# A change to a kernel

A Trainium2 kernel in Tile. Each change is traced through the code before it is run; then its result is given, and at the end why.

## The inputs

From the reference program:

~~~python
D_MODEL = 1024
BATCH = 1
SEQ = 1024
DEPTH = 2
N_MIXERS = 4
ALPHA = (2 * DEPTH) ** 0.25
BETA = (8 * DEPTH) ** -0.25
LN_EPS = 1e-5
ML_HEADS = 4
ML_DV = D_MODEL // ML_HEADS
ML_DK = ML_DV // 2
ML_CHUNK = 64
ML_IN = 2 * ML_HEADS * ML_DK + 2 * D_MODEL + 4 * ML_HEADS
GLA_HEADS = 4
GLA_DK = D_MODEL // 2 // GLA_HEADS
GLA_DV = D_MODEL // GLA_HEADS
GLA_RANK = 16
GLA_TAU = 16.0
GLA_CHUNK = 32
GLA_IN = 2 * GLA_HEADS * GLA_DK + 2 * D_MODEL + 2 * GLA_RANK
LRU_WIDTH = D_MODEL
LRU_BLOCKS = 4
LRU_BW = LRU_WIDTH // LRU_BLOCKS
CONV_WIDTH = 4
LRU_C = 8.0
LRU_IN = 2 * LRU_WIDTH
MLA_HEADS = 8
MLA_NOPE = 128
MLA_ROPE = 64
MLA_DV = 128
MLA_Q_RANK = 384
MLA_KV_RANK = 256
MLA_IN = MLA_Q_RANK + MLA_KV_RANK + MLA_ROPE
ROPE_THETA = 10000.0
Q_BLOCK = 128
N_EXPERTS = 16
EXPERT_FF = 1024
CAPACITY_FACTOR = 2
N_MLSTM = (DEPTH - 0 + N_MIXERS - 1) // N_MIXERS
N_GLA = (DEPTH - 1 + N_MIXERS - 1) // N_MIXERS
N_LRU = (DEPTH - 2 + N_MIXERS - 1) // N_MIXERS
~~~

The reference program's inputs, by name, type and shape:

~~~text
x: float32 [1, 1024, 1024]
positions: int32 [1, 1024]
mlstm_w_in: float32 [1, 1024, 3088]
mlstm_gate_b: float32 [1, 2, 2, 4]
mlstm_norm_g: float32 [1, 1024]
mlstm_w_out: float32 [1, 1024, 1024]
gla_w_in: float32 [1, 1024, 3104]
gla_gate_w: float32 [1, 2, 16, 512]
gla_gate_b: float32 [1, 2, 512]
gla_norm_g: float32 [1, 1024]
gla_w_out: float32 [1, 1024, 1024]
lru_w_in: float32 [0, 1024, 2048]
lru_conv_w: float32 [0, 4, 1024]
lru_conv_b: float32 [0, 1024]
lru_gate_a_w: float32 [0, 2, 4, 256, 256]
lru_gate_a_b: float32 [0, 2, 1024]
lru_gate_x_w: float32 [0, 2, 4, 256, 256]
lru_gate_x_b: float32 [0, 2, 1024]
lru_lambda: float32 [0, 2, 1024]
lru_w_out: float32 [0, 1024, 1024]
mla_w_in: float32 [0, 1024, 704]
mla_q_norm_g: float32 [0, 384]
mla_kv_norm_g: float32 [0, 256]
mla_w_uq: float32 [0, 384, 1536]
mla_w_ukv: float32 [0, 256, 2048]
mla_w_out: float32 [0, 1024, 1024]
moe_router: float32 [2, 1024, 16]
moe_w_gate: float32 [2, 16, 1024, 1024]
moe_w_up: float32 [2, 16, 1024, 1024]
moe_w_down: float32 [2, 16, 1024, 1024]
ln_g: float32 [2, 2, 1024]
ln_b: float32 [2, 2, 1024]
~~~

## The kernel

This version passes the check below. Parts that the changes do not touch are left out, as marked.

~~~python
import math
from contextlib import ExitStack
import numpy as np
import concourse.bass as bass
import concourse.tile as tile
from concourse import mybir
F32 = mybir.dt.float32
F32R = mybir.dt.float32r
BF = mybir.dt.bfloat16
I32 = mybir.dt.int32
U16 = mybir.dt.uint16
AF = mybir.ActivationFunctionType
ALU = mybir.AluOpType
AX = mybir.AxisListType
PSUM = bass.MemoryType.PSUM
DRAM = bass.MemoryType.DRAM
D = 1024
S = 1024
P = 128
NB = S // P
KC = D // P
NP = 2
H = 4
DK = 128
DV = 256
E = 16
CAP = 128
ALPHA = 4.0 ** 0.25
EPS = 1e-5
EPS2 = EPS / ALPHA ** 2
BIG = -1.0e30
class Trunk:
    def __init__(self, ctx, tc, a, out):
        self.ctx, self.tc, self.nc = ctx, tc, tc.nc
        self.a, self.out = a, out
    def split(self, hi, lo, src, eng=None):
        return [self.nc.scalar.activation(hi, src, AF.Copy).ins,
                (eng or self.nc.vector).tensor_sub(lo, src, hi.bitcast(F32)).ins]
    def mm(self, out, l, r, start, stop):
        return self.nc.tensor.matmul(out, l, r, start=start, stop=stop).ins
    def rsqrt(self, pool, out, var, n, eps=EPS):
        nc = self.nc
        v, t, y = (pool.tile([P, n], F32, name=f"rs_{c}{n}", bufs=2) for c in "vty")
# ... lines 44 to 54 left out
    def rsqrt_log(self, pool, out, var, scale, eps):
        nc = self.nc
        v, t, y = (pool.tile([P, 1], F32, name=f"rl_{c}", bufs=2) for c in "vty")
        nc.scalar.activation(t, var, AF.Ln, bias=self.eps[eps], scale=scale)
        nc.scalar.activation(y, t, AF.Exp, scale=-0.5)
        def newton():
            nc.vector.tensor_scalar(v, var, -0.5 * scale, -0.5 * eps, op0=ALU.mult, op1=ALU.add)
            nc.vector.scalar_tensor_tensor(t, y, v, y, op0=ALU.mult, op1=ALU.mult)
            nc.vector.scalar_tensor_tensor(out, t, 1.5, y, op0=ALU.add, op1=ALU.mult)
        return newton
    def consts(self):
        nc = self.nc
        cp = tp = self.cp
        jp = self.yp.tile([P, P], I32, name="y", bufs=6)
        nc.gpsimd.iota(jp, pattern=[[1, P]], base=0, channel_multiplier=-1)
        self.ident = cp.tile([P, P], F32, name="ident")
# ... lines 71 to 73 left out
        for d, (bad, ok) in enumerate(((ALU.is_lt, ALU.is_ge), (ALU.is_gt, ALU.is_le))):
            m = self.mp.tile([P, P], F32, name=f"bigm{d}")
            nc.vector.tensor_scalar(m, jp, 0.0, BIG, op0=bad, op1=ALU.mult)
            self.bigm.append(m)
            m = cp.tile([P, P], F32, name=f"onem{d}")
            nc.vector.tensor_scalar(m, jp, 0.0, None, op0=ok)
            self.onem.append(m)
        self.tri = cp.tile([P, P], BF, name="tri")
        nc.vector.tensor_scalar(self.tri, jp, 0.0, None, op0=ALU.is_ge)
        self.fold = cp.tile([2 * E, E], F32, name="fold")
        nc.vector.tensor_add(self.fold, self.ident[0:2 * E, 0:E], self.ident[0:2 * E, E:2 * E])
        self.slots = cp.tile([P, P], BF, name="slots")
        nc.gpsimd.iota(self.slots, pattern=[[1, P]], base=0, channel_multiplier=0,
                       allow_small_or_imprecise_dtypes=True)
        pi = tp.tile([P, 1], I32, name="pi")
        nc.gpsimd.iota(pi, pattern=[[0, 1]], base=0, channel_multiplier=1)
        self.pcol = cp.tile([P, 1], F32, name="pcol")
        nc.vector.tensor_copy(self.pcol, pi)
        y = lambda dt=F32: self.yp.tile([P, P], dt, name="y", bufs=6)
# ... lines 93 to 97 left out
        j0 = tp.tile([P, 1], F32, name="j0")
        nc.vector.tensor_scalar(j0, self.pcol, 15.5, None, op0=ALU.is_le)
        nc.vector.tensor_copy(jf, j16)
        self.M = cp.tile([P, P], BF, name="M")
# ... lines 102 to 104 left out
        for i, v in enumerate((EPS, EPS2)):
            self.eps[v] = cp.tile([P, 1], F32, name=f"eps{i}")
            nc.vector.memset(self.eps[v], v)
        j8 = tp.tile([P, 1], F32, name="j8")
        nc.vector.tensor_scalar(j8, j0, -8.0, 8.0, op0=ALU.mult, op1=ALU.add)
        nc.vector.tensor_scalar(same, same, j8, None, op0=ALU.mult)
        self.G = cp.tile([P, P], BF, name="G")
        nc.vector.scalar_tensor_tensor(self.G, low, -7.0, same, op0=ALU.mult, op1=ALU.add)
        self.jv = cp.tile([P, 2], BF, name="jv")
        for i, v in enumerate((4096.0, -0.125)):
            nc.vector.tensor_scalar(self.jv[:, i:i + 1], j0, v, None, op0=ALU.mult)
        nc.vector.tensor_scalar(pi, pi, 4, None, op0=ALU.logical_shift_right)
        self.c0 = cp.tile([P, 1], F32, name="c0")
        nc.vector.tensor_scalar(self.c0, pi, 4096.0, None, op0=ALU.mult)
    def pool(self, name, space=None, side=None):
        kw = dict(name=name, bufs=1)
        if space is not None:
            kw["space"] = space
        if side is not None:
            kw["side"] = side
        if space != DRAM:
            kw["reuse_waits"] = "tile"
        return self.tc.tile_pool(**kw)
    def pt(self, shape=(P, 4, P)):
        return self.pst.tile(list(shape), F32, name="pt", bufs=2)
    def bank(self, n=512):
        if self.po is None:
            return self.psp.tile([P, n], F32, name="pp", bufs=self.pps)
        self.nbank += 1
        return self.po.tile([P, n], F32, name="pq" if self.nbank % 4 > 1 else "po", bufs=2)
    def panel(self, w, c0):
        nc = self.nc
        raw = self.wp.tile([P, KC, P], F32, name="wraw", bufs=2)
        nc.sync.dma_start(raw, w[:, c0:c0 + P].rearrange("(c p) n -> p c n", p=P))
        hi = self.wp.tile([P, KC, P], F32R, name="whi", bufs=3)
        lo = self.wp.tile([P, KC, P], F32R, name="wlo", bufs=3)
        self.split(hi, lo, raw)
        return hi, lo
    def gate_panel(self, w):
        nc = self.nc
        raw = self.wp.tile([P, KC, P], F32, name="wraw", bufs=2)[:, :, 0:16]
        nc.sync.dma_start(raw, w.rearrange("(c p) n -> p c n", p=P))
        hi = self.wp.tile([P, KC, P], F32R, name="whi", bufs=3)
        lo = self.wp.tile([P, KC, P], F32R, name="wlo", bufs=3)
        nc.vector.memset(hi.bitcast(F32), 0.0)
        nc.gpsimd.memset(lo.bitcast(F32), 0.0)
        v = lambda x: x.rearrange("p c (g n) -> p c g n", g=4)
        self.split(v(hi)[:, :, :, 0:4], v(lo)[:, :, :, 0:4], v(raw))
        return hi, lo
    def proj_T(self, pan, use, parts=((0, 512), (512, 1024))):
        for (a, b), ps in zip(parts, self.product_T(pan, parts)):
            use(slice(a, b), ps)
    def product_T(self, pan, parts=((0, 512), (512, 1024))):
        hi, lo = pan
        ps = [self.bank(b - a) for a, b in parts]
        xh, xl = self.xh, self.xl
        for c in range(KC):
            for (l, r, k) in ((hi, xh, 0), (lo, xh, 1), (hi, xl, 2)):
                for f, (a, b) in enumerate(parts):
                    self.mm(ps[f], l[:, c, :], r[c][:, a:b],
                            start=(c == 0 and k == 0), stop=(c == KC - 1 and k == 2))
        return ps
    def panel_v(self, w, h, eng=None):
        parts = []
        c0 = 1024 + h * DV
        for u in range(2):
            raw = self.wp.tile([P, 4, DV], F32, name="wraw", bufs=2)
            self.nc.sync.dma_start(raw, w[u * 512:(u + 1) * 512, c0:c0 + DV].rearrange("(c p) n -> p c n", p=P))
            hi = self.wp.tile([P, 4, DV], F32R, name="whi", bufs=3)
            lo = self.wp.tile([P, 4, DV], F32R, name="wlo", bufs=3)
            self.split(hi, lo, raw, eng)
            parts.append((hi, lo))
        return parts
    def proj_v(self, parts, tb, v):
        ps = self.psp.tile([P, DV], F32, name="pp", bufs=self.pps)
        t = slice(tb * P, (tb + 1) * P)
        for c in range(KC):
            hi, lo = parts[c // 4]
            xh, xl = self.xh[c][:, t], self.xl[c][:, t]
            self.mm(ps, xh, hi[:, c % 4, :], start=(c == 0), stop=False)
            self.mm(ps, xh, lo[:, c % 4, :], start=False, stop=False)
            self.mm(ps, xl, hi[:, c % 4, :], start=False, stop=(c == KC - 1))
        self.split(v[0][:, tb, :DV], v[1][:, tb, :DV], ps)
    def new_v(self, l):
        w = DV if l else DV + 2
        v = [self.mp.tile([P, NB, w], F32R, name=n, bufs=1) for n in ("vh", "vl")]
        if l == 0:
            self.nc.gpsimd.memset(v[0][:, :, DV:].bitcast(F32), 1.0)
            self.nc.gpsimd.memset(v[1][:, :, DV:].bitcast(F32), 0.0)
        return v
    def v_head(self, w, h, l):
        pv = self.panel_v(w, h)
        v = self.new_v(l)
        for tb in range(NB):
            self.proj_v(pv, tb, v)
        return v
    def chunk_parts(self, src, n, scale=None):
        nc = self.nc
        hi = self.mp.tile([P, P], F32R, name=n + "h", bufs=self.ahead + 1)
        lo = self.mp.tile([P, P], F32R, name=n + "l", bufs=self.ahead + 1)
        if scale is None:
            self.split(hi, lo, src)
        else:
            nc.scalar.activation(hi, src, AF.Copy, scale=scale)
            nc.vector.scalar_tensor_tensor(lo, src, scale, hi.bitcast(F32), op0=ALU.mult, op1=ALU.subtract)
        return hi, lo
    def chunk_loop(self, parts, step):
        todo = [(i, d) for i in range(NB) for d in range(2)]
        ready = []
        for n, (i, d) in enumerate(todo):
            while len(ready) <= self.ahead and n + len(ready) < len(todo):
                ready.append(parts(*todo[n + len(ready)]))
            step(i, d, ready.pop(0))
    def mm3(self, out, a, b, start, stop):
        self.mm(out, a[0], b[0], start, False)
        self.mm(out, a[0], b[1], False, False)
        self.mm(out, a[1], b[0], False, stop)
    def qk_head(self, w, h, pq=None):
        nc = self.nc
        q = self.mp.tile([P, S], F32, name="qT", bufs=self.qkv_bufs)
        k = self.mp.tile([P, S], F32, name="kT", bufs=self.qkv_bufs)
        self.proj_T(pq or self.panel(w, h * DK), lambda u, ps: nc.scalar.activation(
            q[:, u], ps, AF.Copy, scale=DK ** -0.5))
        self.proj_T(self.panel(w, 512 + h * DK), lambda u, ps: nc.scalar.activation(k[:, u], ps, AF.Copy))
        return q, k
    def head_stats(self, hs, mv, c):
        st = self.mp.tile([P, 6], F32, name="hn_st", bufs=4)
        self.nc.vector.bn_stats(st, hs[:, c, :])
        self.nc.vector.bn_aggr(mv[:, c, :], st)
    def head_norm(self, h, hs, mv):
        nc = self.nc
        sp = self.mp
        rs = sp.tile([P, NB], F32, name="hn_rs", bufs=2)
        self.rsqrt(sp, rs, mv[:, :, 1], NB)
        for tb in range(NB):
            nc.vector.tensor_scalar(hs[:, tb, :], hs[:, tb, :], mv[:, tb, 0:1], rs[:, tb:tb + 1],
                                    op0=ALU.subtract, op1=ALU.mult)
        y = [self.yp.tile([P, S], F32, name="y", bufs=6) if h < 3 else
             self.yp.tile([P, S], F32, name=f"rb{b}", bufs=1) for b in range(2)]
# ... lines 244 to 254 left out
    def gate_panels(self, w, h):
        return [self.panel(w, 2048 + h * DV + b * P) for b in range(2)]
    def gate_apply(self, c, silu, products):
        nc = self.nc
        for f, ps in enumerate(products):
            u = self.ys[c][:, f * 512:(f + 1) * 512]
            t = self.wp.tile([P, 512], F32, name="th", bufs=1)
            nc.scalar.activation(t, ps, AF.Tanh, scale=0.5)
            if silu:
                nc.vector.scalar_tensor_tensor(t, t, 1.0, ps, op0=ALU.add, op1=ALU.mult)
                nc.vector.tensor_mul(u, u, t)
            else:
                nc.vector.scalar_tensor_tensor(u, t, 1.0, u, op0=ALU.add, op1=ALU.mult)
    def gate_out(self, w, h, silu):
        for b in range(2):
            self.gate_apply(2 * h + b, silu, self.product_T(self.panel(w, 2048 + h * DV + b * P)))
    def mlstm_rows(self, pan, gb):
        nc = self.nc
        mp = self.mp
        T = lambda: self.yp.tile([P, S], F32, name="y", bufs=6)
        bias = mp.tile([P, 1], F32, name="gbias")
        nc.sync.dma_start(bias, gb)
        G = T()
        self.proj_T(pan, lambda u, ps: nc.scalar.activation(G[:, u], ps, AF.Identity, bias=bias))
        mk = self.yp.tile([P, S], BF, name="y", bufs=6)[0:36]
# ... lines 280 to 282 left out
        F, B, M, W = T()[0:36], T()[0:36], T()[0:36], T()[0:36]
        I = G[0:36]
# ... lines 285 to 295 left out
        U, R = I, B
        nc.vector.tensor_sub(U, I, B)
        nc.vector.tensor_sub(R, B, M)
        MP = mp.tile([36, NB], F32, name="MP")
        RE = mp.tile([36, NB], F32, name="RE")
# ... lines 301 to 307 left out
        self.rw = self.dp.tile([2, 2 * H, S], F32, name="rw")
        def store(i, x):
            for d in range(2):
                nc.sync.dma_start(self.rw[i, d * H:(d + 1) * H, :], x[32 * d:32 * d + H])
# ... lines 312 to 315 left out
        WS = F
        nc.vector.tensor_add(c3(WS), c3(U), bc(RE))
        nc.scalar.activation(WS, WS, AF.Exp)
        nc.scalar.activation(M, M, AF.Exp, scale=-1.0)
        yield
        self.cols = []
        for x, n in ((U, "ucol"), (WS, "wscol"), (M, "flcol")):
# ... lines 323 to 325 left out
            col = mp.tile([P, NB, 36], F32, name=n)
            nc.vector.tensor_copy(col, ps)
            self.cols.append(col)
    def mlstm_mix(self, h, q, k, v):
# ... lines 330 to 332 left out
        hs = sp.tile([P, NB, DV], F32, name="hs")
        mv = sp.tile([P, NB, 2], F32, name="hn_mv", bufs=2)
        pr, qw, wc = [], [], []
        for d in range(2):
            r = self.yp.tile([P, S], F32, name=f"rb{d}", bufs=1)
            nc.sync.dma_start(r, self.rw[0, d * H + h:d * H + h + 1, :].to_broadcast([P, S]))
            w = sp.tile([P, S], F32, name=f"wb{d}", bufs=1)
            nc.sync.dma_start(w, self.rw[1, d * H + h:d * H + h + 1, :].to_broadcast([P, S]))
            e = sp.tile([P, NB], F32, name=f"wc{d}", bufs=2)
# ... lines 342 to 357 left out
        C = [sp.tile([P, DV + 2], F32, name=f"C{d}", bufs=1) for d in range(2)]
        Cp = [None, None]
        def parts(i, d):
            c = i if d == 0 else NB - 1 - i
            t = slice(c * P, (c + 1) * P)
            x = {"p": self.chunk_parts(pr[d][:, t], "p")}
            if i:
                x["q"] = self.chunk_parts(qw[d][:, t], "q")
            if i < NB - 1:
                kt = self.pt((P, P))
                nc.tensor.transpose(kt, k[:, t], self.ident)
                x["k"] = self.chunk_parts(kt, "k", wscol[:, c, 32 * d + h:32 * d + h + 1])
            return x
        def step(i, d, x):
# ... lines 372 to 375 left out
            if i < NB - 1:
                kv = self.psn.tile([P, DV + 2], F32, name="pn", bufs=3)
# ... lines 378 to 382 left out
                Cp[d] = [sp.tile([P, DV + 2], F32R, name=f"C{n}{d}", bufs=2) for n in "hl"]
                self.split(*Cp[d], C[d])
            num = self.psn.tile([P, DV + 2], F32, name="pn", bufs=3)
# ... lines 386 to 388 left out
            den = sp.tile([P, 2], F32, name="den", bufs=4)
# ... lines 390 to 400 left out
    def gla_gates(self, w_glr, gw, gb):
# ... lines 402 to 404 left out
        self.la = self.dp.tile([2 * H, DK, S], F32, name="la") if self.general else {}
        gl = self.yp.tile([P, S], F32R, name="y", bufs=6) if self.general else \
            self.mp.tile([P, S], F32R, name="gl")
        wg = self.mp.tile([P, KC, P], F32, name="qT", bufs=self.qkv_bufs)
        nc.gpsimd.dma_start(wg, w_glr.rearrange("(c p) n -> p c n", p=P))
        def weights(j, eng):
            raw = self.mp.tile([P, 2, P], F32, name="gr")
            eng.dma_start(raw, gw.rearrange("p (d h n) -> p d h n", d=2, h=H)[:, :, j])
            W = self.mp.tile([P, 2, P], F32R, name="gw")
            nc.gpsimd.tensor_copy(W, raw)
            nc.gpsimd.tensor_sub(W[32:64], raw[32:64], W[32:64].bitcast(F32))
            return W
        W = weights(0, nc.gpsimd)
        B = self.mp.tile([P, 2 * H], F32, name="gb")
        nc.gpsimd.dma_start(B, gb)
        yield
        pan = self.wp.tile([P, KC, P], F32R, name="whi", bufs=3)
        nc.scalar.activation(pan, wg, AF.Copy)
        nc.vector.tensor_sub(pan[:, :, 96:], wg[:, :, 96:], pan[:, :, 96:].bitcast(F32))
        for i in range(4):
            yield
            u = slice(i * 256, i * 256 + 256)
            ps = self.bank(256)
            for c in range(KC):
                for x in (self.xh, self.xl):
                    self.mm(ps, pan[:, c, :], x[c][:, u], c == 0 and x is self.xh, c == KC - 1 and x is self.xl)
            nc.scalar.activation(gl[:, u], ps, AF.Copy)
            nc.vector.tensor_sub(gl[64:96, u], ps[64:96], gl[64:96, u].bitcast(F32))
        yield
        for i in range(2 * H):
            g = i % 2 * H + i // 2
            if i % 2 == 0:
                yield
            if self.general:
                z, t = (self.yp.tile([P, S], F32, name="y", bufs=6) for _ in range(2))
            else:
                z, t = self.stage(i % 2), self.stage(2 + i % 2)
            for f in range(2):
                u = slice(f * 512, (f + 1) * 512)
                ps = self.psp.tile([P, 512], F32, name="pp", bufs=self.pps)
# ... lines 445 to 454 left out
            if i % 2 and i < 7:
                W = weights(i // 2 + 1, nc.sync)
    def masked_add(self, pr, ps, mask):
        nc = self.nc
        for i in range(0, 4, 2):
            tm = self.mp.tile([P, 2, P], F32, name="prt", bufs=1)
            nc.vector.tensor_mul(tm, ps[:, i:i + 2], mask[:, None, :].to_broadcast([P, 2, P]))
            nc.vector.tensor_add(pr[:, i:i + 2], pr[:, i:i + 2], tm)
    def scores(self, k, q, f):
        ps = self.pt()
        for i in range(4):
            t = slice((f * 4 + i) * P, (f * 4 + i + 1) * P)
            self.mm(ps[:, i, :], k[:, t], q[:, t], True, True)
        return ps
    def gla_fast(self, h, q, k):
# ... lines 470 to 472 left out
        for d in range(2):
            g = d * H + h
            la = self.la.pop(g)
            B = sp.tile([P, S], F32, name=f"wb{d}", bufs=1)
# ... lines 477 to 491 left out
        for f in range(2):
            pr = sp.tile([P, 4, P], F32, name="pr", bufs=2)
# ... lines 494 to 502 left out
    def gla_general(self, h, q, k):
# ... lines 504 to 506 left out
        prs = [sp.tile([P, 4, P], F32, name="pr", bufs=2) for f in range(2)]
# ... lines 508 to 512 left out
        for d in range(2):
            Q = self.yp.tile([P, S], F32, name=f"rb{d}", bufs=1)
            K = sp.tile([P, S], F32, name=f"wb{d}", bufs=1)
            T = sp.tile([P, S], F32, name="gT", bufs=1)
# ... lines 517 to 520 left out
            for lev in range(7):
# ... lines 522 to 533 left out
                T2 = sp.tile([P, m], F32, name=f"gT{lev}", bufs=2 if lev == 6 else 1)
                nc.vector.tensor_mul(T2, w[:, :, 0], w[:, :, 1])
                T = T2
# ... lines 537 to 540 left out
    def level_masks(self):
        nc = self.nc
        sp = self.mp
        self.lmask = [sp.tile([P, 7, P], BF, name=f"lmask{d}") for d in range(2)]
        x = self.yp.tile([P, P], I32, name="y", bufs=6)
        y = self.yp.tile([P, P], I32, name="y", bufs=6)
        z = self.yp.tile([P, P], F32, name="y", bufs=6)
# ... lines 548 to 555 left out
    def gla_mix(self, h, q, k, v):
        nc = self.nc
        sp = self.mp
        hs = sp.tile([P, NB, DV], F32, name="hs")
        mv = sp.tile([P, NB, 2], F32, name="hn_mv", bufs=2)
        general = self.general
        qd, kd, gd, prs = (self.gla_general if general else self.gla_fast)(h, q, k)
        C = [sp.tile([P, DV], F32, name=f"C{d}", bufs=1) for d in range(2)]
# ... lines 564 to 577 left out
        def step(i, d, x):
# ... lines 579 to 581 left out
            if i < NB - 1:
                kv = self.psn.tile([P, DV], F32, name="pn", bufs=2)
                self.mm3(kv, x["k"], vc, True, True)
                Cp[d] = [sp.tile([P, DV], F32R, name=f"C{n}", bufs=3) for n in "hl"]
# ... lines 586 to 598 left out
            if first or i:
                o = self.psn.tile([P, DV], F32, name="pn", bufs=2)
                if first:
                    self.mm3(o, x["p"], vc, True, i == 0)
                if i:
                    self.mm3(o, x["q"], old, not first, True)
            if first:
                nc.vector.tensor_copy(hs[:, c, :], o)
# ... lines 607 to 611 left out
    def mixer(self, l, general=False):
# ... lines 613 to 619 left out
        with self.pool("mp", side="right") as self.mp, ExitStack() as ps:
            def psums():
                self.pps = 4 if l else 3
                self.psp = ps.enter_context(self.pool("psp", PSUM))
                self.psn = ps.enter_context(self.pool("psn", PSUM))
# ... lines 625 to 629 left out
            if l == 0:
                self.ones = self.cp.tile([P, P], BF, name="ones")
# ... lines 632 to 638 left out
                rows = self.mlstm_rows(pg, a["gate_b0"])
                next(rows)
                q, k = self.qk_head(w, 0, pq)
                next(rows, None)
                v = self.v_head(w, 0, l)
            else:
                if general:
                    self.level_masks()
                if not general:
                    self.gb2 = self.ln2_rows(0, self.stage)
                pv = self.panel_v(w, 0, nc.gpsimd)
                v = self.new_v(l)
                src = self.reload_x2() if general else self.ln2(0, False)
                x = next(src)
                gates = self.gla_gates(a["w_glr"], a["gla_gw"], a["gla_gb"])
                next(gates)
                def project(tb):
                    if tb == NB - 1:
                        next(gates)
                    self.proj_v(pv, tb, v)
                    if tb % 2 and tb < NB - 1:
                        next(gates)
                for tb in range(NB):
                    if tb:
                        x = next(src)
                    for f in range(2):
                        pt = self.pt()
# ... lines 666 to 669 left out
                    if tb == 1:
                        with self.tc.issue_after(ins[0]), self.tc.issue_after(ins[1]):
                            next(gates)
                    if tb:
                        project(tb - 1)
                    if tb == NP and not general:
                        ps.close()
                        psums()
                project(NB - 1)
                for _ in range(5 if general else 2):
                    next(gates, None)
                with (ExitStack() if general else self.tc.issue_after(self.last_row)):
                    pq = self.panel(w, 0)
                q, k = self.qk_head(w, 0, pq)
            for h in range(H):
                norm = mix(h, q, k, v)
                if h < 3:
                    norm()
                    q, k = self.qk_head(w, h + 1)
                    if l:
                        next(gates, None)
                    if h:
                        self.gate_out(w, h - 1, l == 1)
# ... lines 693 to 701 left out
    def load_x(self, c0, c1):
        nc, a = self.nc, self.a
        for c in range(c0, c1):
            raw = self.stage(c % 4)
            n = S if c else S // 2
            for i in range(0, S, n):
                u = slice(i, i + n)
                nc.sync.dma_start(raw[:, u], a["xT"][c * P:(c + 1) * P, u])
                self.split(self.xh[c][:, u], self.xl[c][:, u], raw[:, u])
    def wout_chunk(self, w, c, pool, raw):
        nc = self.nc
        nc.sync.dma_start(raw, w[c * P:(c + 1) * P, :])
        hi = pool.tile([P, D], F32R, name="woh", bufs=4)
        lo = pool.tile([P, D], F32R, name="wol", bufs=4)
        g = self.ng[:, c:c + 1]
        nc.scalar.activation(hi, raw, AF.Copy, scale=g)
        nc.vector.scalar_tensor_tensor(lo, raw, g, hi.bitcast(F32), op0=ALU.mult, op1=ALU.subtract)
        return hi, lo
    def bcast_row(self, t, row):
        self.last_row = self.nc.sync.dma_start(t, row[None, :].to_broadcast([P, row.shape[-1]])).ins
        return t
    def router(self, l, bl, po):
        nc, a = self.nc, self.a
        room = bl.tile([P, D], F32, name="xr", bufs=4)
# ... lines 726 to 729 left out
        gb = self.bs.tile([P, KC, 2], F32, name="gb1")
        nc.sync.dma_start(gb[:, :, 0], a["ln_g"][l, 0].rearrange("(c p) -> p c", p=P))
        nc.sync.dma_start(gb[:, :, 1], a["ln_b"][l, 0].rearrange("(c p) -> p c", p=P))
        for i in range(2):
            nc.vector.tensor_mul(ws[:, :, i, :], wr, gb[:, :, i:i + 1].to_broadcast([P, KC, E]))
        self.wrs = self.bs.tile([P, KC, 2 * E], F32R, name="wrs")
        self.split(self.wrs[:, :, 0:E], self.wrs[:, :, E:], ws[:, :, 0, :])
        nc.gpsimd.memset(one, 1.0)
        pr = po.tile([P, 2 * E], F32, name="pm", bufs=1)
        for c in range(KC):
            nc.tensor.matmul(pr, one, ws[:, c].rearrange("p i e -> p (i e)"), start=c == 0, stop=c == KC - 1)
        self.rc = self.bs.tile([P, 2 * E], F32, name="rc")
        nc.vector.tensor_copy(self.rc, pr)
    def out_block(self, l, tb, wo, bl, po, prev):
        nc, a = self.nc, self.a
        t = slice(tb * P, (tb + 1) * P)
        s = bl.tile([P, D], F32, name="xr", bufs=4)
        nc.sync.dma_start(s, (self.x2 if l else a["x"])[t, :])
        yh = self.br.tile([P, KC, P], F32R, name="yh", bufs=2)
        yl = self.br.tile([P, KC, P], F32R, name="yl", bufs=2)
        for c in range(KC):
            self.split(yh[:, c, :], yl[:, c, :], self.ys[c][:, t])
        if tb == 3:
            self.tc.keep_in_program_order(nc.scalar.preload_act_table_set("natural_log_exp_and_others"))
        ps = [self.bank() for _ in range(2)]
        st = self.bs.tile([P, 2, 6], F32, name="ln_st", bufs=2)
        halves = [slice(f * 512, (f + 1) * 512) for f in range(2)]
        steps = self.out_rest(tb, s, st, bl, po)
        def product(c, fs):
            wh, wl = wo[c]
            for (x, r, k) in ((yh, wh, 0), (yh, wl, 1), (yl, wh, 2)):
                for f in fs:
                    self.mm(ps[f], x[:, c, :], r[:, halves[f]], c == 0 and k == 0, c == KC - 1 and k == 2)
        def add(u, f):
            nc.vector.scalar_tensor_tensor(s[:, u], s[:, u], ALPHA, ps[f][:, u.start - f * 512:u.stop - f * 512],
                                           op0=ALU.mult, op1=ALU.add)
        if tb < NB - 1:
            for c in range(KC):
                product(c, (0, 1))
                if c in (1, 3, 7) and prev is not None:
                    next(prev, None)
            for f in range(2):
                add(halves[f], f)
            for f in range(2):
                nc.vector.bn_stats(st[:, f, :], s[:, halves[f]])
            next(steps)
        else:
            for c in range(KC):
                product(c, (0,))
                if c in (1, 4):
                    next(prev)
            add(halves[0], 0)
            nc.vector.bn_stats(st[:, 0, :], s[:, halves[0]])
            for c in range(KC):
                product(c, (1,))
                if c == 5:
                    next(steps)
                    next(prev)
            for i in (512, 768):
                add(slice(i, i + 256), 1)
            nc.vector.bn_stats(st[:, 1, :], s[:, halves[1]])
        return steps
    def out_rest(self, tb, s, st, bl, po):
        nc = self.nc
        t = slice(tb * P, (tb + 1) * P)
        last = tb == NB - 1
        xt = [self.xe.tile([P, KC, P], F32R, name=n) for n in ("ehi", "elo")]
        pl = po.tile([2 * E, P], F32, name="pl", bufs=1)
        mv = self.bs.tile([P, 2], F32, name="ln_mv", bufs=2)
        rs = self.bs.tile([P, 1], F32, name="ln_rs", bufs=2)
        def turn(f, n=4):
            for j in range(f * 4, f * 4 + 4, n):
                pt = self.pt((P, n, P))
                for i in range(n):
                    nc.tensor.transpose(pt[:, i, :], s[:, (j + i) * P:(j + i + 1) * P], self.ident)
                ins = self.split(xt[0][:, j:j + n, :], xt[1][:, j:j + n, :], pt)
            return ins
        def logits(f):
            for k in range(2):
                for c in range(f * 4, f * 4 + 4):
                    self.mm(pl, self.wrs[:, c, :], xt[k][:, c, :], c + k == 0, c + k == KC)
        if last:
            turn(0)
            yield
            logits(0)
            hi = turn(1, 2)
# ... lines 816 to 820 left out
        else:
            nc.vector.bn_aggr(mv, st)
            self.rsqrt(self.bs, rs, mv[:, 1:2], 1)
            yield
            turn(0)
            turn(1)
            yield
            logits(0)
            logits(1)
        ls = self.bs.tile([2 * E, P], F32, name="ls", bufs=2)
        nc.scalar.activation(ls, pl, AF.Copy)
        pm = po.tile([P, E], F32, name="pm", bufs=1)
        nc.tensor.matmul(pm, ls, self.fold, start=True, stop=True)
        lg = self.rq.tile([P, E], F32, name="lg", bufs=2)
        nc.vector.scalar_tensor_tensor(lg, self.rc[:, 0:E], mv[:, 0:1], pm, op0=ALU.mult, op1=ALU.subtract)
        nc.vector.scalar_tensor_tensor(lg, lg, rs, self.rc[:, E:], op0=ALU.mult, op1=ALU.subtract, reverse1=True)
        m = self.bs.tile([P, 1], F32, name="sm_m", bufs=2)
        nc.vector.tensor_reduce(m, lg, axis=AX.X, op=ALU.max, negate=True)
        z = self.bs.tile([P, 1], F32, name="sm_z", bufs=2)
        self.exp = nc.scalar.activation(lg, lg, AF.Exp, bias=m, accum_out=z).ins
        nc.vector.reciprocal(z, z)
        rep = self.rq.tile([P, 8, E], F32, name="rep", bufs=1)
        nc.vector.tensor_scalar(rep, lg[:, None, :].to_broadcast([P, 8, E]), z, None, op0=ALU.mult)
        aff = self.aff[:, tb, :]
        def rows():
            pt = self.pt((P, P))
            nc.tensor.transpose(pt, rep.rearrange("p j e -> p (j e)"), self.ident)
            w = pt.bitcast(U16)
            top = self.rq.tile([P, P], U16, name="top", bufs=2)
            nc.vector.tensor_scalar(top, w[:, 0::2], 15, None, op0=ALU.logical_shift_right)
            ins = nc.vector.scalar_tensor_tensor(self.ah[:, t], w[:, 1::2], 2.0, top, op0=ALU.mult, op1=ALU.add)
            low = lambda: nc.vector.tensor_scalar(self.al[:, t], w[:, 0::2], 32767, None, op0=ALU.bitwise_and)
            if last:
                self.fill.append(low)
            else:
                low()
# ... lines 857 to 860 left out
        tmp = self.rq.tile([P, E], F32, name="tmp", bufs=2)
        def gates():
            nc.vector.tensor_copy(aff, rep[:, 0, :])
            nc.vector.tensor_scalar(tmp, aff, 1.0 / ALPHA, None, op0=ALU.mult)
            for k in (2, 3):
                nc.vector.tensor_copy(aux[:, :, k], tmp)
                nc.vector.tensor_sub(tmp, tmp, aux[:, :, k])
            nc.vector.tensor_copy(aux[:, :, 4], tmp)
        def row(k, u):
            y = s[:, u]
            if k == 0:
                nc.vector.scalar_tensor_tensor(y, y, mv[:, 0:1], self.g1t[:, u], op0=ALU.subtract, op1=ALU.mult)
            else:
                nc.vector.scalar_tensor_tensor(y, y, rs, self.b1t[:, u], op0=ALU.mult, op1=ALU.add)
        def store(eng):
            self.stored = eng.dma_start(self.x1[t, :], s).ins
            if not last:
                eng.dma_start(self.acc[t, :], s)
        if last:
            self.fill += [gates] + [lambda k=k, i=i: row(k, slice(i, i + 256)) for k in range(2) for i in range(0, D, 256)]
            self.store = store
        else:
# ... lines 883 to 885 left out
            store(nc.gpsimd if tb > 4 else nc.sync)
        yield
        if not last:
            rows()
        yield
    def route(self, bl):
        nc = self.nc
# ... lines 893 to 899 left out
        junk = bl.tile([P, S], BF, name="xr", bufs=4)
        half = []
        x, thr = self.ah, CAP - 0.5
        for n in range(2):
            ks = range(12, -1, -3)
            inds = bp.tile([P, 6], BF, name="inds", bufs=2)
            def cands(i, last=False):
                if i == 0:
                    return self.c0
                c = self.pt((P, 1))
                self.mm(c, self.M, self.jv[:, 0:1], True, False)
                if last:
                    self.mm(c, self.M, self.jv[:, 1:2], False, False)
                for m in range(i):
                    self.mm(c, self.G, inds[:, m:m + 1], False, m == i - 1)
                return c
            for i, k in enumerate(ks):
                cnt = bp.tile([P, 1], F32, name="cnt", bufs=2)
                ins = nc.vector.tensor_scalar(junk, x, cands(i), None, op0=ALU.is_ge, op1=ALU.add, accum_out=cnt)
                if n == 1 and i == 0:
                    thr = bp.tile([P, 1], F32, name="thr")
# ... lines 921 to 923 left out
                if self.fill:
                    with self.tc.issue_after(ins.ins):
                        self.fill.pop(0)()
                    if not self.fill:
                        self.store(nc.gpsimd)
            c = cands(len(ks), True)
            if n == 0:
                nb = bp.tile([P, 1], F32, name="nb")
                ins = nc.vector.tensor_scalar(nb, c, -1.0, -0.5, op0=ALU.mult, op1=ALU.add)
                gt = bp.tile([P, 1], F32, name="gt")
                nc.scalar.activation(bl.tile([P, S], BF, name="xr", bufs=4), x, AF.Sign, bias=nb, accum_out=gt)
                with self.tc.issue_after(ins.ins):
                    nc.vector.scalar_tensor_tensor(self.al, x, c, self.al, op0=ALU.is_equal, op1=ALU.mult)
            hb = bp.tile([P, 1], I32, name=f"half{n}")
# ... lines 938 to 940 left out
        lo = bp.tile([P, 1], I32, name="lo")
# ... lines 942 to 944 left out
        ge = self.rq.tile([P, NB, 2, E], BF, name="ge")
        tmp = self.rq.tile([P, NB, E], F32, name="tmp8")
# ... lines 947 to 963 left out
        self.rows0 = self.rows_of(0, bl.tile([P, NB, P], BF, name="xr", bufs=4),
                                  bp.tile([P, 1], I32, name="half0"), bp.tile([P, 1], F32, name="nb"))
        with self.tc.issue_after(self.last_gate):
            ranks(slice(1, E), E - 1)
    def warm(self, n):
        pt = self.pt()
        for _ in range(n):
            self.mm(pt, self.ones, self.ones[:, None, :].to_broadcast([P, 4, P]), True, True)
    def rows_of(self, e, oh, idx, gate):
        nc = self.nc
        for c in range(NB):
            nc.vector.tensor_scalar(oh[:, c, :], self.slots, self.pos[:, c, e:e + 1], None, op0=ALU.is_equal)
        pi = self.pt((P, 5))
        for c in range(NB):
            self.mm(pi, oh[:, c, :], self.aux[:, c, e, :], c == 0, c == NB - 1)
        with nc.allow_low_precision(reason="whole numbers below 1024"):
            nc.vector.tensor_reduce(idx, pi[:, 0:2], axis=AX.X, op=ALU.add)
        self.last_gate = nc.vector.tensor_reduce(gate, pi[:, 2:5], axis=AX.X, op=ALU.add).ins
        return idx, gate
# ... lines 983 to 985 left out
    def weight_units(self, l):
        a = self.a
        g, u, d = (a["moe_w_" + n][l] for n in ("gate", "up", "down"))
        order = []
        for e in range(E):
            order += [(g, e), (u, e)] + [(d, e - 1)] * (e > 0)
        order.append((d, E - 1))
        for m, e in order:
            for q in range(4):
                yield m[e][q * 256:(q + 1) * 256, :].rearrange("(c p) n -> p c n", p=P)
    def slot(self):
        k = self.nfetch % (self.R1 + self.R2)
        self.nfetch += 1
        if k < self.R1:
            return self.ring1.tile([P, 2, D], F32, name="raw1", bufs=self.R1)
        return self.new2[self.order[k - self.R1]]()
    def fetch(self, n, eng=None):
        for _ in range(n):
            src = next(self.units, None)
            if src is None:
                return
            raw = self.slot()
            self.fetched = (eng or self.nc.sync).dma_start(raw, src).ins
            self.raws += [(raw[:, 0, :], False), (raw[:, 1, :], True)]
    def weights(self, eng=None):
        raw, done = self.raws.pop(0)
        self.nhalf += 1
        hi, lo = (self.xe.tile([P, D], F32R, name=n) if self.nhalf % 3 == 1 else
                  self.ep.tile([P, D], F32R, name=n, bufs=2) for n in ("ehi", "elo"))
        self.ends = self.split(hi, lo, raw, eng)
        return hi, lo, done
    def experts(self, ep, pe):
        nc = self.nc
        st = {}
        new = lambda n: ep.tile([P, D], F32, name=n, bufs=2 if n == "xg" else 1)
        parts = lambda n: [ep.tile([P, KC, P], F32R, name=n + i, bufs=1) for i in ("hi", "lo")]
# ... lines 1022 to 1024 left out
        first["oh"] = ep.tile([P, NB, P], BF, name="oh", bufs=1)
# ... lines 1026 to 1029 left out
        def lead(i):
            u, k = halves[list(slots)[i]]
            return nc.gpsimd.dma_start(head[i], self.lead[u][:, k, :]).ins
        def gather(e):
            if e:
                idx, gate = self.rows_of(e, first.pop("oh", None) or ep.tile([P, NB, P], BF, name="oh", bufs=1),
                                         ep.tile([P, 1], I32, name="idx", bufs=5),
                                         ep.tile([P, 1], F32, name="gate", bufs=5))
# ... lines 1038 to 1043 left out
            if e == E - 1:
                rel = st[e]["rel"] = ep.tile([P, NP], F32, name="rel")
# ... lines 1046 to 1048 left out
        def transposed(x, n):
            hi, lo = first.pop(n, None) or parts(n)
            for f in range(2):
                pt = self.pt()
                for i in range(4):
                    nc.tensor.transpose(pt[:, i, :], x[:, (f * 4 + i) * P:(f * 4 + i + 1) * P], self.ident)
                self.ends = self.split(hi[:, f * 4:f * 4 + 4, :], lo[:, f * 4:f * 4 + 4, :], pt)
            return hi, lo
        def pair():
            return [pe.tile([P, 512], F32, name="pe", bufs=4) for _ in range(2)]
        ready = [self.pre]
        self.first_unit = True
        def after(*ins):
            st = ExitStack()
            for i in ins:
                st.enter_context(self.tc.issue_after(i))
            return st
        def product(x, between=None):
            ps = pair()
            for kc in range(KC):
                hi, lo, done = ready.pop(0) if ready else self.weights()
                for (l, r, k) in ((x[0], hi, 0), (x[1], hi, 1), (x[0], lo, 2)):
                    for f in range(2):
                        ins = self.mm(ps[f], l[:, kc, :], r[:, f * 512:(f + 1) * 512],
                                      kc == 0 and k == 0, kc == KC - 1 and k == 2)
                if done and self.first_unit:
                    self.first_unit = False
                elif done:
                    self.fetch(1)
                if kc == 5 and between:
                    between()
            self.tail = ins
            return ps
        def down(e, between=None):
            s = st.pop(e)
            ps = product(s["h"], between)
            o = new("xg" if e == E - 2 else "oe")
            nc.scalar.activation(o[:, :512], ps[0], AF.Copy, scale=s["gate"])
            if e < E - 1:
                nc.scalar.activation(o[:, 512:], ps[1], AF.Copy, scale=s["gate"])
            else:
                nc.vector.tensor_scalar(o[:, 512:], ps[1], s["gate"], None, op0=ALU.mult)
            nc.gpsimd.indirect_dma_start(out=self.acc, out_offset=bass.IndirectOffsetOnAxis(ap=s["idx"][:, :1], axis=0),
                                         in_=o, in_offset=None, compute_op=ALU.add)
            return o
        def parts_of(o, names, bufs):
            hi, lo = (ep.tile([P, D], F32R, name=n, bufs=bufs) for n in names)
            for f in range(2):
                u = slice(f * 512, (f + 1) * 512)
                self.split(hi[:, u], lo[:, u], o[:, u])
            return hi, lo
        def combine(acc, hot, rows):
            sums = []
            for b in range(NP):
                ps = pair()
                for f in range(2):
                    u = slice(f * 512, (f + 1) * 512)
                    nc.tensor.matmul(ps[f], self.ident, acc[:, b, u], start=True, stop=False)
                for k in range(2):
                    for f in range(2):
                        self.mm(ps[f], hot[:, b, :], rows[k][:, f * 512:(f + 1) * 512], False, k == 1)
                sums.append(ps)
            return sums
# ... lines 1112 to 1133 left out
        for e in range(E):
            if e == E - 1:
                hot = ep.tile([P, NP, P], F32R, name="xg", bufs=2)
# ... lines 1137 to 1163 left out
    def ln2_rows(self, l, tile):
        return [self.bcast_row(tile(i), self.a[n][l, 1]) for i, n in enumerate(("ln_g", "ln_b"))]
    def ln2(self, l, final):
        nc, a = self.nc, self.a
        sp = self.lp if final else self.mp
        if final:
            gt, bt = self.ln2_rows(l, lambda i: sp.tile([P, D], F32, name=f"gb{i}"))
            junk = sp.tile([P, D], F32, name="junk")
            xs = [sp.tile([P, D], F32, name="x", bufs=8) for _ in range(NB)]
        else:
            hs = sp.tile([P, NB, DV], F32, name="hs").rearrange("p a b -> p (a b)")
            xs = [self.yp.tile([P, D], F32, name="y", bufs=6) for _ in range(5)]
            xs += [self.stage(i) for i in (2, 3)] + [hs[:, D:]]
            junk = hs[:, :D]
            gt, bt = self.gb2
        for tb, x in enumerate(xs[NP:], NP):
            nc.sync.dma_start(x, self.acc[tb * P:(tb + 1) * P, :])
        halves = [slice(f * 512, (f + 1) * 512) for f in range(2)]
        def stats(tb):
            m = sp.tile([P, 2], F32, name="ln_m", bufs=4)
            rs = sp.tile([P, 1], F32, name="ln_rs", bufs=4)
            src = self.sums[tb] if tb < NP else [xs[tb][:, u] for u in halves]
            if tb < NP:
                st = sp.tile([P, 2, 6], F32, name="ln_st", bufs=2)
# ... lines 1188 to 1196 left out
        def norm(tb, m, rs, newton):
            x = xs[tb]
            if tb < NP:
                for f, u in enumerate(halves):
                    nc.vector.scalar_tensor_tensor(x[:, u], self.sums[tb][f], m[:, 0:1], gt[:, u],
                                                   op0=ALU.subtract, op1=ALU.mult)
# ... lines 1203 to 1211 left out
        def run_ahead(n):
            while len(ready) < n:
                b = next(todo, None)
                if b is None:
                    return
                ready.append(stats(b))
        for tb, x in enumerate(xs):
            if tb >= NP:
                run_ahead(3)
# ... lines 1221 to 1225 left out
            nc.sync.dma_start((self.out if final else self.x2)[tb * P:(tb + 1) * P, :], x)
            yield x
    def stage(self, i):
        if i < 2:
            return self.yp.tile([P, S], F32, name=f"rb{i}", bufs=1)
        return self.mp.tile([P, S], F32, name=f"wb{i - 2}", bufs=1)
    def reload_x2(self):
        for tb in range(NB):
            x = self.yp.tile([P, D], F32, name="y", bufs=6)
            self.nc.sync.dma_start(x, self.x2[tb * P:(tb + 1) * P, :])
            yield x
    def layer(self, l, general=False):
        nc, a = self.nc, self.a
        p = "gla" if l else "mlstm"
        right, left, rows = ExitStack(), ExitStack(), ExitStack()
        with right:
            self.yp = right.enter_context(self.pool("yp", side="right"))
            with left:
                self.wp = left.enter_context(self.pool("wp"))
                xp = left.enter_context(self.pool("xp"))
                self.xhT = xp.tile([P, KC, S], F32R, name="xh")
                self.xlT = xp.tile([P, KC, S], F32R, name="xl")
# ... lines 1248 to 1250 left out
                self.br = right.enter_context(self.pool("br", side="right"))
                self.po = po = rows.enter_context(self.pool("po", PSUM))
                for n, shape in (("pm", [P, 2 * E]), ("pl", [2 * E, P])):
                    po.tile(shape, F32, name=n)
                for n in ("pq", "po"):
                    po.tile([P, 512], F32, name=n, bufs=2)
                self.nbank = -1
                self.ng = self.br.tile([P, KC], F32, name="ng")
                nc.sync.dma_start(self.ng, a[p + "_norm_g"][0].rearrange("(c p) -> p c", p=P))
                nc.vector.tensor_scalar(self.ng, self.ng, 0.5, None, op0=ALU.mult)
                wo = [self.wout_chunk(a[p + "_w_out"][0], c, self.br,
                                      self.wp.tile([P, D], F32, name="wraw", bufs=2)) for c in range(4)]
# ... lines 1263 to 1267 left out
            with self.pool("bs") as self.bs, self.pool("bl") as bl, self.pool("bw") as bw:
                wo += [self.wout_chunk(a[p + "_w_out"][0], c, bw, bl.tile([P, D], F32, name="xr", bufs=4))
                       for c in range(4, 8)]
                self.pos = self.rp.tile([P, NB, E], F32, name="pos")
                self.aux = self.rp.tile([P, NB, E, 5], BF, name="aux")
                self.ah = rq.tile([P, S], U16, name="ah")
                self.al = rq.tile([P, S], U16, name="al")
                self.aff = rq.tile([P, NB, E], F32, name="aff")
                for c in range(NB):
                    nc.gpsimd.memset(self.aux[:, c, :, 0], float(c * P))
                nc.gpsimd.tensor_copy(self.aux[:, :, :, 1], self.pcol[:, :, None].to_broadcast([P, NB, E]))
                self.router(l, bl, po)
                self.g1t = self.bcast_row(bl.tile([P, D], F32, name="g1t"), a["ln_g"][l, 0])
                self.b1t = self.bcast_row(bl.tile([P, D], F32, name="b1t"), a["ln_b"][l, 0])
                units = list(self.weight_units(l))
                self.lead = [units.pop(i) for i in sorted(self.apart, reverse=True)][::-1]
                self.units, self.nfetch, self.raws = iter(units), 0, []
                prev = None
                for tb in range(NB):
                    prev = self.out_block(l, tb, wo, bl, po, prev)
                    if tb == 1:
                        self.fetch(self.R1)
                for _ in prev:
                    pass
                self.route(bl)
            rows.close()
            self.po = None
        self.pe = ExitStack()
        pe = self.pe.enter_context(self.pool("pe", PSUM, "right"))
        with self.pool("ring2", side="right") as self.ring2, self.pool("ep", side="right") as ep:
            new = lambda i: self.ring2.tile([P, 2, D], F32, name=f"raw2{i}")
            first = [new(i) for i in range(self.R2)]
            self.new2 = [lambda i=i, f=[t]: f.pop() if f else new(i) for i, t in enumerate(first)]
            self.fetch(self.R2)
            self.experts(ep, pe)
        self.lst.close()
    def decay_flag(self):
        nc = self.nc
        with self.pool("fl") as fp:
            m = fp.tile([P, 1], F32, name="fl_m")
            nc.vector.tensor_reduce(m, self.gend, axis=AX.XY, op=ALU.min)
            pt = self.pt((1, P))
            nc.tensor.transpose(pt, m, self.ident)
            r = fp.tile([1, 1], F32, name="fl_r")
            nc.vector.tensor_reduce(r, pt, axis=AX.X, op=ALU.min)
            nc.vector.tensor_scalar(self.flag, r, self.limit, None, op0=ALU.is_lt)
    def finish(self):
        with self.pool("lp") as self.lp:
            for _ in self.ln2(1, True):
                pass
    limit = math.exp(-60.0)
    def run(self):
        nc, tc = self.nc, self.tc
        self.lst, self.po = ExitStack(), None
        self.cp = self.ctx.enter_context(self.pool("consts"))
        self.dp = self.ctx.enter_context(self.pool("dr", DRAM))
        self.pst = self.ctx.enter_context(self.pool("pst", PSUM))
        self.x1 = self.dp.tile([S, D], F32, name="x1")
        self.x2 = self.dp.tile([S, D], F32, name="x2")
        self.acc = self.dp.tile([S, D], F32, name="acc")
        self.gend = self.cp.tile([P, 2 * H, NB], F32, name="gend")
        self.flag = self.cp.tile([1, 1], I32, name="flag")
# ... lines 1330 to 1371 left out
def kernel(**inputs):
# ... lines 1373 to 1376 left out
    a = {n: nc.dram_tensor(f"in_{n}_dram", v.shape, mybir.dt.from_np(v.dtype), kind="ExternalInput").ap()
         for n, v in arrays.items()}
    out = nc.dram_tensor("out_0_dram", (S, D), F32, kind="ExternalOutput").ap()
# ... lines 1380 to 1385 left out
~~~

## The check

Each version is built for the chip and then run in the instruction-level simulator with its race detector on. The run must end, and the outputs must be finite and agree with the reference within bounds. A version can fail by a data race, a semaphore race, a deadlock, NaN or inf, wrong values, a read of memory that it has not written, or a refusal by the build. The simulator fills memory that was never written with NaN and refuses most reads of bytes that still belong to an earlier tile. Tile gives a tile its slot at its first write; tiles of one tag take their slots in the order in which the code first writes them, while other ready work may be reordered; a deadlock over slots is found when the kernel is built.

## Change 1, to the kernel above

~~~diff
--- before.py
+++ after.py
@@ -740,7 +740,7 @@
             nc.tensor.matmul(pr, one, ws[:, c].rearrange("p i e -> p (i e)"), start=c == 0, stop=c == KC - 1)
         self.rc = self.bs.tile([P, 2 * E], F32, name="rc")
         nc.vector.tensor_copy(self.rc, pr)
-    def out_block(self, l, tb, wo, bl, po, prev):
+    def out_block(self, l, tb, wo, bl, po):
         nc, a = self.nc, self.a
         t = slice(tb * P, (tb + 1) * P)
         s = bl.tile([P, D], F32, name="xr", bufs=4)
@@ -765,9 +765,11 @@
                                            op0=ALU.mult, op1=ALU.add)
         if tb < NB - 1:
             for c in range(KC):
+                if c == KC // 2:
+                    yield
                 product(c, (0, 1))
-                if c in (1, 3, 7) and prev is not None:
-                    next(prev, None)
+                if c in (1, 3, 7) and self.prev is not None:
+                    next(self.prev, None)
             for f in range(2):
                 add(halves[f], f)
             for f in range(2):
@@ -777,18 +779,18 @@
             for c in range(KC):
                 product(c, (0,))
                 if c in (1, 4):
-                    next(prev)
+                    next(self.prev)
             add(halves[0], 0)
             nc.vector.bn_stats(st[:, 0, :], s[:, halves[0]])
             for c in range(KC):
                 product(c, (1,))
                 if c == 5:
                     next(steps)
-                    next(prev)
+                    next(self.prev)
             for i in (512, 768):
                 add(slice(i, i + 256), 1)
             nc.vector.bn_stats(st[:, 1, :], s[:, halves[1]])
-        return steps
+        self.prev = steps
     def out_rest(self, tb, s, st, bl, po):
         nc = self.nc
         t = slice(tb * P, (tb + 1) * P)
@@ -1282,12 +1284,16 @@
                 units = list(self.weight_units(l))
                 self.lead = [units.pop(i) for i in sorted(self.apart, reverse=True)][::-1]
                 self.units, self.nfetch, self.raws = iter(units), 0, []
-                prev = None
-                for tb in range(NB):
-                    prev = self.out_block(l, tb, wo, bl, po, prev)
+                self.prev = None
+                blocks = [self.out_block(l, tb, wo, bl, po) for tb in range(NB)]
+                for tb in range(2):
+                    next(blocks[tb])
+                for tb, block in enumerate(blocks):
+                    for _ in block:
+                        pass
                     if tb == 1:
                         self.fetch(self.R1)
-                for _ in prev:
+                for _ in self.prev:
                     pass
                 self.route(bl)
             rows.close()
~~~

### Trace

1. The diff, hunk by hunk.
   - `out_block` loses its `prev` parameter. It touches tag `xr` (bufs 4), `yh`/`yl` (bufs 2) and two PSUM banks from `bank()`.
   - In the branch `tb < NB - 1` a `yield` appears before `product(4, ...)`, so the method becomes a generator. The calls on the previous block's tail now go through `self.prev`.
   - In the last block the three `next(prev)` become `next(self.prev)`.
   - `return steps` becomes `self.prev = steps`, executed when a block's body ends.
   - In `layer`, eight generators are made, the first two are advanced to their yield, then each is drained in order. `self.fetch(self.R1)` stays after block 1, and the drain of the last tail uses `self.prev`.

2. Does the last block still execute at all? With `tb = 7` the body reaches no `yield`, but it is a generator because one is present in the text. `for _ in block: pass` runs it from start to end. It closes by that loop.

3. Do the PSUM banks of the two overlapping blocks coincide? `self.nbank` starts at -1. If the lines left out after that take no bank, block 0 takes counts 0 and 1; `nbank % 4 > 1` is false, so both are `po`. Block 1 would then take 2 and 3, both `pq`. Each tag has bufs 2, so four separate banks hold the two half-finished sums. Each bank's group is started once, by `c == 0 and k == 0`, and stopped at `c == KC - 1`. The Trainium skill's PSUM page says a second group's first matmul clears written bits in its own 2 KiB bank only; [P, 512] fp32 is exactly one bank, so block 1 does not disturb block 0's sums. No fault here.

4. Do `yh`, `yl` and `s` have room? `yh`/`yl` have two slots each, taken by blocks 0 and 1. Block 2 starts only after block 1 has been drained, and by then the readers of block 0's copy, its products, have all been written in the code. For `s`, the first writes follow the order: `wout_chunk` loads, the router's `room`, block 0, block 1. Four slots of `xr` cover blocks 0 and 1 together. No cyclic wait on slots appears in these lines.

5. How many steps does a block's tail need? `out_rest` for a block that is not last yields:
   - first after `self.rsqrt(self.bs, rs, ...)`;
   - second after `turn(0)` and `turn(1)`;
   - third after the logits, softmax and `store(nc.gpsimd if tb > 4 else nc.sync)`;
   - fourth after `rows()`.

   The block itself runs `next(steps)` once, so three more are needed. Formerly the following block gave them at `c in (1, 3, 7)`.

6. Who gives those three steps to block 0's tail now? By hand:
   - `next(blocks[0])`: c = 0..3 are issued. At c = 1 and 3 `self.prev` is None, so nothing happens. It stops at c = 4.
   - `next(blocks[1])`: c = 0..3 are issued. At c = 1 and 3 `self.prev` is still None, because block 0 has not reached `self.prev = steps`. Both calls are skipped by `self.prev is not None`.
   - Draining block 0: c = 4..7, at c = 7 `self.prev` is None. Then `next(steps)` runs stage one, and `self.prev` becomes tail 0.
   - Draining block 1: c = 4..7. Only c = 7 matches, so `next(self.prev, None)` is called once: tail 0 does `turn(0)`, `turn(1)` and stops at its second yield. Block 1 then runs its own `next(steps)` and overwrites `self.prev` with tail 1.

   After that no variable refers to tail 0. It is abandoned after two of its four stages.

7. Is tail 0 picked up elsewhere? The only later drain is `for _ in self.prev`, which holds tail 7. `blocks[0]` is exhausted, and draining it does not advance its local `steps`. So `logits`, the softmax, `store` and `rows` for tb = 0 are never emitted.

8. Do the middle blocks behave? Block 2 starts fresh with `self.prev` = tail 1 and calls at c = 1, 3, 7, which gives tail 1 its three steps. Blocks 3 to 6 are alike. Block 7 calls on tail 6 at c = 1, at c = 4, and at c = 5 of the second loop: three steps. Tail 7 has one step from `next(steps)` and the rest from the final loop. Only tail 0 is lost.

9. What memory is left unwritten? In tail 0 the missing stages include:
   - `self.ah[:, t]` and `self.al[:, t]` for columns 0:128, written only in `rows()`;
   - `aff = self.aff[:, 0, :]`, plus block 0's gate parts of `aux` (positions 2, 3, 4), written in `gates()`. The caller in the non-last branch is left out, but it lies within `out_rest` after the second yield;
   - rows 0:128 of `self.x1` and `self.acc`, written only in `store`.

   The other writers of `ah`: none in the printed lines; the tile is created in `layer` with no memset. `aux` has memset and copy only for positions 0 and 1. Parts of `route` are left out, but nothing printed fills columns 0:128.

10. Who reads these first? `route` sets `x, thr = self.ah, CAP - 0.5` and issues `nc.vector.tensor_scalar(junk, x, cands(i), None, op0=ALU.is_ge, op1=ALU.add, accum_out=cnt)` over all 1024 columns. It reads `ah[:, 0:128]`, bytes nobody wrote under that name. They are either never-written memory or bytes left by earlier tiles of pools now closed. In either case the simulator refuses the read. Later, `rows_of` reads `self.aux[:, c, e, :]` with c = 0, whose positions 2..4 are unwritten BF16. The gather and the `ln2` load of `self.acc` rows would also take unwritten DRAM.

11. Could the build refuse or lock first? `mv`, `rs` and the `ehi`/`elo` parts of tail 0 are written and not read by a missing stage, which leaves early releases rather than endless waits. `pl` of tail 0 is requested but never written, so by first-write slot assignment it holds none. The `ehi`/`elo` tiles of `xe` pass to tail 1 after the writers finish. No deadlock follows from the printed lines.

12. Weighing. The overlap itself is clean: banks, slots and accumulation groups hold. The lost tail 0 is certain on every schedule. Its first consequence is `route` reading `ah[:, 0:128]`, which nothing wrote, in layer 0. The forecast is a failure by a read of unwritten or stale memory.

Verdict before the run: it reads memory that it has not written, or goes out of bounds (chance of passing: 2 in 100).

### Result

The version read memory that it had not written, or went out of bounds.

~~~text
RuntimeError: Attempt to read data for sbuf tensor ah_4866 (id: 812) accessed memory that's potentially conflicting with
  - xh_77 (line 1248, 
~~~

## Trying a fix

Steps 6 and 10 found this fault. `ah_4866` (id 812) is the tensor read; `xh_77` is the earlier tensor of the closed `xp`, and line 1248, before the cut, belongs to it. Tail 0 needs three calls from block 1 after its `yield`.

~~~diff
--- before.py
+++ after.py
@@ -769,5 +769,5 @@
                     yield
                 product(c, (0, 1))
-                if c in (1, 3, 7) and self.prev is not None:
+                if c in ((4, 5, 7) if tb == 1 else (1, 3, 7)) and self.prev is not None:
                     next(self.prev, None)
             for f in range(2):
~~~

When block 1 resumes, `self.prev` holds tail 0, so c = 4, 5 and 7 give its three missing stages before tail 1 replaces it. Columns 0:128 of `ah` and the rows of `x1` and `acc` get written. Tails still follow one another, so `pl`, `pm` and `xe` keep their order. The early `s` of block 1 fits the four `xr` slots. What remains is a fault in left-out lines that the abandoned tail hid. Chance of passing: 90 in 100.

The patched version passed the check.

The run confirms that three calls at c = 4, 5 and 7 complete tail 0 with the overlap kept; the patched version was not run on a chip. It cures the fault, and adds no ordering for tiles. It gives up the old spacing for this tail: its second stage follows the first after one product of block 1. The None guard at the same line stays and could hide another lost step.

## Why change 1 failed

The deciding rule, that bytes still belonging to an earlier tile may not be read, is the checker's. Before the change each block ran after its predecessor had returned `steps`, so `prev` was a live tail at c = 1, 3 and 7 in blocks 1 to 6 and at the three calls of block 7, and only block 0 met None. A chip would be harmed too: by the code, block 0's routing rows and its `store` into `self.x1` and `self.acc` are missing.

The trace in hindsight. The forecast was right, by the right cause; step 6 decided it by running the two priming calls, and the passing run of the patched version bears it out.

- Step 1: "the three `next(prev)`" of the last block are two lines in the diff, which run three times.
- Step 9: `self.x1` and `self.acc` rows "written only in `store`" is false for `acc`: `down` also scatter-adds into it. `al` "written only in `rows()`" is false as well: `route` rewrites it in place.
- Step 10: "the `ln2` load of `self.acc` rows" 0:128 is false: the loop over `xs[NP:]` with `NP = 2` loads from row 256; blocks 0 and 1 come from `self.sums`.

Step 10 left stale or never-written bytes open; the message settles stale bytes. The later reads were never reached in a run. Step 9's caller of `gates()` and step 10's first reader in `route` rested partly on left-out lines. Step 3's bank counts also assume that the lines left out after `self.nbank = -1` take no bank.

To carry over. When straight-line code becomes generators that are primed ahead, count the steps each pending tail receives in the new order, and treat a None guard on the shared handle as a place where required steps vanish without an error.
